# A change to a kernel

A Trainium2 kernel in raw Bass. Each change is traced through the code before it is run; then its result is given, and at the end why.

## The inputs

From the reference program:

~~~python
D_MODEL = 1024
BATCH = 1
SEQ = 512
DEPTH = 1
CHUNK = 64
Q_BLOCK = 128
SB_HEADS = 8
SB_HEAD_DIM = 64
DA_HEADS = 4
DA_HEAD_DIM = 64
SB_WIDTH = SB_HEADS * SB_HEAD_DIM
DA_WIDTH = DA_HEADS * 2 * DA_HEAD_DIM
IN_WIDTH = 3 * SB_WIDTH + 3 * DA_WIDTH
N_BRANCH = 2
ROPE_THETA = 500000.0
ROPE_DIM = DA_HEAD_DIM // 4
D_FF = ((8 * D_MODEL // 3 + 255) // 256) * 256
EPS = 1e-6
NEG_INF = -1e30
DEPTH_2 = 2
N_A_LAYERS = DEPTH_2 // 2
N_B_LAYERS = DEPTH_2 - N_A_LAYERS
CONV_WIDTH = 31
FOX_HEADS = 16
FOX_HEAD_DIM = D_MODEL // FOX_HEADS
MEM_LEN = 256
MEM_HEADS = 4
MEM_HEAD_DIM = D_MODEL // MEM_HEADS
D_FF_2 = 4 * D_MODEL
RMS_EPS = 1e-6
LN_EPS = 1e-5
_drawn_inputs = setup_inputs
def setup_inputs(seed=0):
    out = dict(first_inputs(seed))
    for name, value in second_inputs(seed + 1).items():
        if name != "x":
            out[name + "_2"] = value
    return out
def setup_inputs(seed=0):
    import zlib
    import numpy as np
    out = dict(_drawn_inputs(seed))
    spreads = {}
    factors = {'g_mix': 2.729,
     'g_q': 4.988,
     'g_k': 6.311,
     'lam_q1': 8.0,
     'lam_k2': 3.271,
     'g_sub': 5.567,
     'b_gate': 8.0,
     'g_ffn': 4.05,
     'norm_mix_g_2': 4.217,
     'norm_mem_g_2': 8.0,
     'norm_memsrc_g_2': 8.0,
     'conv_pw1_b_2': 8.0,
     'conv_dw_b_2': 5.806,
     'conv_ln_g_2': 3.746,
     'conv_ln_b_2': 8.0,
     'conv_pw2_b_2': 3.119,
     'kv_norm_g_2': 7.291,
     'norm_ff_g_2': 3.988}
    for name, (base, spread) in spreads.items():
        noise = np.random.default_rng([zlib.crc32(name.encode()), seed]).standard_normal(out[name].shape)
        drawn = base * np.exp(spread * noise) if base else spread * noise
        out[name] = __import__('jax').numpy.asarray(drawn.astype(out[name].dtype))
    for name, factor in factors.items():
        out[name] = (out[name] * factor).astype(out[name].dtype)
    return out
~~~

## The kernel

This version passes the check below. Parts that the changes do not touch are left out, as marked.

~~~python
from contextlib import ExitStack
import numpy as np
import concourse.bass as bass
from concourse import mybir
P = 128
T = 512
D = 1024
KD = D // P
QB = T // P
MEM = 256
MB = MEM // P
FF1 = 2816
# ... lines 13 to 15 left out
PAIRS = SBW // P
FOX_PAIRS = D // P
FOX_HEADS = 16
MEM_HEADS = 4
TAPS = 31
PE_TAPS = 5
# ... lines 22 to 28 stand in the diff
LAMBDA_INIT = 0.2
F32 = mybir.dt.float32
F32R = mybir.dt.float32r
BF16 = mybir.dt.bfloat16
U16 = mybir.dt.uint16
# ... lines 34 to 40 left out
COL = {}
# ... lines 42 to 47 left out
VEC_COLS = 4 * P
def bfloat16_bits(a):
    return (np.ascontiguousarray(a, np.float32).view(np.uint32) >> 16).astype(np.uint16)
def shape_constants():
# ... lines 52 to 59 left out
    before = (row < col).astype(np.float32)
    half_mean = (row // 64 == col // 64).astype(np.float32) / 64
    turn = np.zeros((P, P), np.float32)
    for base in (0, 64):
# ... lines 64 to 70 left out
    for base in (0, 64):
# ... lines 72 to 84 left out
class Units:
# ... lines 86 to 89 left out
    def take(self):
        self.n += 1
        return self.n - 1
    def count(self, n, each=1):
        if self.turn is None:
            return n * each
        return self.turn * (self.per * each) + n * each
    def loop(self, eng, turns, per):
        assert per % 2 == 0
        return _Loop(self, eng, turns, per)
class _Loop:
    def __init__(self, units, eng, turns, per):
        self.units, self.eng, self.turns, self.per = units, eng, turns, per
# ... lines 103 to 113 left out
TOTAL = 8 * PAIRS + 8 + 8 + 8 + 2 * FF1_TILES + 3 * 8 + 2 * KD + 8 + 2 * (16 + 8 * 2 * FF2_GROUPS) \
# ... lines 115 to 124 left out
def pick(x, i):
    if isinstance(i, int):
        return x[:, i]
    v = x[:, bass.ds(i, 1)]
    if len(v.shape) == 2:
        return v
    names = "abc"[:len(v.shape) - 2]
    return v.rearrange(f"p o {' '.join(names)} -> p (o {names[0]}) {' '.join(names[1:])}")
def span(x, start, size):
    return x[:, start:start + size] if isinstance(start, int) else x[:, bass.ds(start, size)]
def build(nc, A, out, stop=None):
    with ExitStack() as ctx:
# ... lines 137 to 140 left out
        HH = at("h_hi", 16, [P, KD, T], F32R)
        HL = at("h_lo", 32, [P, KD, T], F32R)
        RAW = at("raw", 48, [P, 2, KD, P])
        WH = at("w_hi", 56, [P, 2, KD, P], F32R)
        WL = at("w_lo", 64, [P, 2, KD, P], F32R)
        XN = at("x_rows", 80, [P, QB, D])
# ... lines 147 to 151 left out
        FH = at("f_hi", 80, [P, 8, T], F32R)
        FL = at("f_lo", 96, [P, 8, T], F32R)
        SG = at("f_gate", 112, [P, 2, T])
        F = at("f_full", 116, [P, 2, T])
# ... lines 156 to 205 left out
        RS = at("rs", 180, [P, T])
# ... lines 207 to 228 left out
        ST = at("stats", 199, [P, 64])
# ... lines 230 to 239 left out
        VEC = at("vec", 202.75, [P, VEC_COLS])
        SMALL = at("small", 204.75, [P, 64])
# ... lines 242 to 245 left out
        LAM, GSUB, FGB, EPSC, EPSL = (SMALL[:, i:i + 1] for i in range(5))
        BANKS = [ctx.enter_context(nc.psum_tensor(f"bank{i}", [P, 512], F32)) for i in range(8)]
        GB = BANKS[0:2]
        SBK = BANKS[2:6]
# ... lines 250 to 252 left out
        def sb_block(e, t):
            g, c = SB_IN[t]
            return sb_bank(e, g)[:, c:c + (t + 1) * P]
        def sb_part(x, g):
# ... lines 257 to 262 stand in the diff
            def __getattr__(self, name):
                if name not in self.made:
                    self.made[name] = ctx.enter_context(nc.semaphore(name))
                return self.made[name]
        s = Sems()
        raw_in = [s.raw_in0, s.raw_in1]
        bank_free = [s.bank_free0, s.bank_free1]
# ... lines 270 to 277 left out
        def _(sp):
            U = Units()
            def load(*halves):
                n = U.take()
                if n >= 2:
                    sp.wait_ge(s.w_lo, U.count(n - 1))
                for k0, src in halves:
                    k, c = src.shape[1], src.shape[2]
                    sp.dma_start(RAW[:, n % 2, k0:k0 + k, 0:c], src).then_inc(raw_in[n % 2], 16)
            def unit(w, col, k0=0, nk=KD, width=P):
                h = nk - 4
                c = slice(col, col + width) if isinstance(col, int) else bass.ds(col, width)
                load((0, w[:, k0:k0 + 4, c]), (4, w[:, k0 + 4:k0 + 4 + h, c]))
            def x_rows(half, done):
                for b in range(QB):
                    c = slice(half * T, (half + 1) * T)
                    sp.dma_start(XN[:, b, c], A["x"][0, b * P:(b + 1) * P, c]).then_inc(done, 16)
# ... lines 295 to 309 stand in the diff
            with U.loop(sp, PAIRS, 4) as i:
                heads(i, 3 * SBW, PAIRS)
            with U.loop(sp, 4, 2) as i:
                for j in range(2):
                    unit(w_gate, i * (2 * P) + (8 + j) * P)
# ... lines 315 to 323 left out
            def mem_load(slot, name, layer, m):
                c = slice(m * P, (m + 1) * P) if isinstance(m, int) else bass.ds(m * P, P)
                for k0 in (0, 4):
                    sp.dma_start(MW[slot][:, k0:k0 + 4, :], W[name][layer][:, k0:k0 + 4, c]).then_inc(mw_in[slot], 16)
# ... lines 328 to 385 left out
            for b in range(QB):
                sp.wait_ge(s.y_left, b + 1)
                sp.wait_ge(s.y_right, b + 1)
                sp.dma_start(out[0, b * P:(b + 1) * P, :], YR[:, b, :]).then_inc(s.y_out, 16)
            sp.wait_ge(s.y_out, 16 * QB)
        @block.gpsimd
        def _(pool):
            finals = [KD]
            def squares(x, ready, acc, width=T, done=None, tiles=KD):
# ... lines 395 to 403 left out
                last.then_inc(s.sumsq if done is None else done, 1)
            def last_squares():
                squares(X, lambda k: pool.wait_ge(s.x_final, finals[0] + k + 1), ACC, tiles=KD - 1)
            def x_squares():
                squares(X, lambda k: pool.wait_ge(s.x_final, finals[0] + k + 1), ACC)
# ... lines 409 to 415 stand in the diff
                .then_inc(s.first_in, 16)
            for i, t in enumerate((LATER, BEFORE, HALF_MEAN, TURN)):
                pool.dma_start(t[:], A["first"][:, i * P:(i + 1) * P]).then_inc(s.first_in, 16)
            pool.dma_start(COS[:], A["first"][:, 4 * P:4 * P + T]).then_inc(s.first_in, 16)
            pool.dma_start(SIN[:], A["first"][:, 4 * P + T:4 * P + 2 * T]).then_inc(s.first_in, 16)
            pool.dma_start(NAR[:].bitcast(U16), A["narrow"][:, 0:3 * P].rearrange("p (a b) -> p a b", b=P))\
                .then_inc(s.first_in, 16)
            pool.dma_start(UNSEEN[:].bitcast(U16), A["narrow"][:, 3 * P:4 * P]).then_inc(s.first_in, 16)
            pool.wait_ge(s.first_in, 16 * 13)
            def sb_masks(p):
                for i, (e, t) in enumerate((e, t) for e in range(2) for t in (0, 2, 1, 3)):
# ... lines 427 to 429 left out
                    pool.tensor_tensor(d, d, BEFORE[:], ALU.mult).then_inc(s.sb_spm, 1)
            def da_squares(n):
                for t, x in enumerate((QN, KN)):
                    pool.wait_ge(s.da_staged, n * 3 + (t + 1))
                    pool.tensor_tensor(SQD[:, t, :], x[:], x[:], ALU.mult).then_inc(s.da_sq, 1)
                for t, x in enumerate((QN, KN)):
                    pool.wait_ge(s.da_qn, n * 2 + (t + 1))
                    pool.tensor_tensor(RSD[t][:], x[:], COS[:], ALU.mult).then_inc(s.da_cos, 1)
# ... lines 438 to 442 left out
            pool.dma_start(MROWS[:], A["mem_2"][0].rearrange("(b p) d -> p b d", p=P)).then_inc(s.mem_in, 16)
            squares(MX, lambda k: pool.wait_ge(s.mem_cols, k // 2 + 1), ACCM, MEM, s.mem_sumsq)
            pool.wait_ge(s.mem_rs, 1)
            for k in range(KD):
                pool.tensor_tensor(MX[:, k, :], MX[:, k, :], RSM[:], ALU.mult).then_inc(s.mem_normed, 1)
            x_squares()
            for layer in range(2):
# ... lines 450 to 452 left out
                if layer == 0:
                    pool.dma_start(SEL[:].bitcast(U16), A["heads"].rearrange("p (h m) -> p h m", m=P)).then_inc(s.sel_in, 16)
                    pool.memset(CP[:], 0.0).then_inc(s.cp_zero, 1)
        @block.scalar
        def _(act):
            U = Units()
            norms, tiles = [1], [0]
            def split(v):
                act.wait_ge(raw_in[v % 2], U.count(2 * (v // 2 + 1), 16))
# ... lines 462 to 472 stand in the diff
                    evac(GB[n % 2], bank_free[n % 2])
            def norm(eps=EPSC, dst=None, src=TR):
                if dst is None:
                    act.wait_ge(s.ms, norms[0] + 1)
# ... lines 477 to 484 left out
                act.activation(dst[:], dst[:], ACT.Exp, scale=-0.5).then_inc(done, 1)
            finals = [0]
            def gained(m, gains):
                act.wait_ge(s.x_final, finals[0] + m + 1)
                for g, hi, _ in gains:
                    act.activation(pick(hi, m), pick(X, m), ACT.Identity, scale=span(VEC[:], m + g, 1))\
                        .then_inc(s.xg_hi, 1)
            def last_sums(gains, pieces=None):
                with U.loop(act, 4, 2) as i:
                    for j in range(2):
                        m = i * 2 + j
                        step(lambda bank, free: gained(m, gains), pieces(m) if pieces else ())
                finals[0] += KD
            def first_high(k):
# ... lines 499 to 508 stand in the diff
                act.wait_ge(s.xg_lo, k + 1)
                act.activation(X[:, k, :], X_BANKS[k][:], ACT.Copy).then_inc(s.x_final, 1)
            for k in range(4, 6):
                first_high(k)
            split(1)
            for k in range(6, KD):
# ... lines 515 to 531 stand in the diff
                    act.activation(dst[:].rearrange("p a b -> p (a b)"), src[:], ACT.Copy).then_inc(sem_out, 1)
                return f
            def sb_high(p):
                def oh():
                    act.wait_ge(s.sb_av, p * 2 + 2)
                    act.activation(pick(OAH, p), OB[:], ACT.Copy).then_inc(s.sb_oh, 1)
                return [] if p is None else [oh]
            def sb_constants():
                act.wait_ge(s.first_in, 16 * 13)
                act.activation(MINUS_FROM[:], LATER[:], ACT.Copy).then_inc(s.sb_hi, 1)
                act.activation(MINUS_ONES[:], ONES, ACT.Copy, scale=-1.0).then_inc(s.sb_hi, 1)
            def sb_split(p):
                def f():
                    act.wait_ge(s.sb_staged, p * 3 + 2)
                    if p >= 2:
                        act.wait_ge(s.sb_c, (p - 1) * 8)
                    act.activation(QH[p % 2][:], QN[:], ACT.Copy).then_inc(s.sb_hi, 1)
                    act.activation(KH[p % 2][:], KN[:], ACT.Copy).then_inc(s.sb_hi, 1)
                return f
# ... lines 551 to 564 left out
                    def f():
                        for g in range(3):
                            act.wait_ge(s.sb_spm, p * 8 + (4 * e + g + 2))
                            act.activation(sb_part(SPH[e], g), SP[e][g][:], ACT.Copy).then_inc(s.sb_sh, 1)
# ... lines 569 to 575 left out
            def da_pieces(n, prev):
# ... lines 577 to 583 left out
                def ex(b):
                    def f():
                        w = (b + 1) * P
                        act.wait_ge(s.da_nm, n * 4 + (b + 1))
                        for c, dst in enumerate((P1, P2)):
                            act.activation(dst[:, b % 2, 0:w], SBK[(2 * b + c) % 4][:, 0:w], ACT.Exp, scale=0.125,
                                           bias=ST[:, 8 * b + c:8 * b + c + 1],
                                           accum_out=ST[:, 8 * b + 2 + c:8 * b + 3 + c]).then_inc(s.da_exp, 1)
# ... lines 592 to 598 left out
                def f():
                    w = (b + 1) * P
                    act.wait_ge(s.da_tr, n * 4 + (b + 1))
                    act.activation(PT[:, b % 2, 0:w], TR[:, 0:w], ACT.Copy).then_inc(s.da_pt, 1)
                return f
            def squares(n):
                act.wait_ge(s.da_av, n * 4 + QB)
                for b in range(QB):
                    act.activation(ON[:, b, :], OB[:, b * P:(b + 1) * P], ACT.Square,
                                   accum_out=ST[:, 32 + b:33 + b])
            def root_log():
                act.activation(ST[:, 36:40], ST[:, 32:36], ACT.Ln, scale=1.0 / P, bias=EPSC)
            def root_exp():
                act.activation(ST[:, 40:44], ST[:, 36:40], ACT.Exp, scale=-0.5).then_inc(s.da_ro, 1)
            def da_late(n):
# ... lines 614 to 620 left out
                def oh():
                    act.wait_ge(s.da_g, n + 1)
                    act.activation(pick(OBH, n), DT2[:], ACT.Copy).then_inc(s.da_oh, 1)
                return [] if n is None else [da_pt(n, QB - 1), power, root, oh]
# ... lines 625 to 631 stand in the diff
            group([None] * 4, first[:1] + [sb_high(PAIRS - 1) + first[1]] + first[2:])
            with U.loop(act, PAIRS - 2, 4) as i:
                group([None] * 4, da_pieces(i + 1, i))
            group([None] * 4, da_pieces(PAIRS - 1, PAIRS - 2))
            group([None] * 4, [da_late(PAIRS - 1)[0:2], da_late(PAIRS - 1)[2:], [], []])
            act.wait_ge(s.gates_in, 1)
            with U.loop(act, 4, 2) as i:
                for j in range(2):
# ... lines 640 to 645 left out
                    def merged(bank, free):
                        act.wait_ge(s.mg_f, m + 1)
                        act.activation(pick(MGH, m), pick(GATES, m), ACT.Copy).then_inc(s.mg_hi, 1)
                    step(merged, [act.drain, sigmoids])
# ... lines 650 to 656 left out
            for tiles1 in (8, 8, 6):
                with U.loop(act, tiles1 // 2, 4) as i:
                    for j in range(2):
# ... lines 660 to 662 left out
                        def hidden(bank, free):
                            act.wait_ge(s.ff_full, i * 2 + (done + j + 1))
                            act.activation(pick(FH, i * 2 + j), F[:, j, :], ACT.Copy).then_inc(s.ff_hi, 1)
# ... lines 666 to 677 left out
            def memory_high(m):
                def f():
                    for layer in range(2):
                        act.activation(pick(MN[layer], m), pick(MX, m), ACT.Identity,
                                       scale=span(VEC[:], m + COL["norm_memsrc_g_2"] + KD * layer, 1)).then_inc(s.mn, 1)
# ... lines 683 to 772 left out
            relus = [0]
            def mlp(gains):
                for g in range(FF2_GROUPS):
                    with U.loop(act, 4, 2) as i:
                        for j in range(2):
                            n = relus[0]
                            def hidden(bank, free):
                                act.wait_ge(s.rl_full, i * 2 + (n + j + 1))
                                act.activation(pick(FH, i * 2 + j), F[:, j, :], ACT.Copy).then_inc(s.rl_hi, 1)
# ... lines 782 to 797 left out
            for layer in range(2):
# ... lines 799 to 823 left out
                    def f():
                        act.wait_ge(s.fx_staged, p * 3 + 2)
                        if not isinstance(p, int) or p > 0:
                            act.wait_ge(s.fx_s, p * 8)
                        act.activation(FQH[:], FQN[:], ACT.Copy).then_inc(s.fx_hi, 1)
                        act.activation(FKH[:], FKN[:], ACT.Copy).then_inc(s.fx_hi, 1)
                    return f
                def fox_pieces(p, prev, more=True):
                    def ex(x):
                        def f():
                            w = (x // 2 + 1) * P
                            act.wait_ge(s.fx_nm, p * 8 + (x + 1))
                            act.activation(FP[:, x % 2, 0:w], SBK[x % 4][:, 0:w], ACT.Exp, bias=ST[:, x:x + 1],
                                           accum_out=ST[:, 8 + x:9 + x]).then_inc(s.fx_exp, 1)
                        return f
                    def pt(x):
                        def f():
                            w = (x // 2 + 1) * P
                            act.wait_ge(s.fx_tr, p * 8 + (x + 1))
                            act.activation(FPT[:, x % 2, 0:w], TR[:, 0:w], ACT.Copy).then_inc(s.fx_pt, 1)
# ... lines 844 to 857 left out
            act.activation(ST[:, 40:44], TR[:, 0:QB], ACT.Sqrt, bias=EPSC).then_inc(s.y_rs, 1)
            act.wait_ge(s.y_turned, KD)
            act.wait_ge(s.y_rs, 2)
            for b in range(QB):
                act.activation(YR[:, b, T:D], SBK[b][:], ACT.Copy, scale=ST[:, 44 + b:45 + b]).then_inc(s.y_right, 1)
            assert U.n == TOTAL, (U.n, TOTAL)
        @block.vector
        def _(dve):
            U = Units()
            norms, tiles = [0], [0]
            def split(v):
# ... lines 869 to 884 stand in the diff
                norms[0] += 1
            def scaled(dst, scale=None, done=None, ready=None):
                def f(bank, free):
                    if ready is not None:
                        ready()
                    if scale is None:
                        dve.tensor_tensor(dst, bank[:], RS[:], ALU.mult).then_inc(free, 1)
                    else:
                        dve.scalar_tensor_tensor(out=dst, in0=bank[:], scalar=scale, in1=RS[:], op0=ALU.mult,
                                                 op1=ALU.mult).then_inc(free, 1)
# ... lines 895 to 898 left out
            def gained(m, gains, base):
                n = len(gains)
                for i, (g, hi, lo) in enumerate(gains):
                    dve.wait_ge(s.xg_hi, m * n + (base + i + 1))
                    dve.scalar_tensor_tensor(out=pick(lo, m), in0=pick(X, m), scalar=span(VEC[:], m + g, 1),
                                             in1=pick(hi, m).bitcast(F32), op0=ALU.mult, op1=ALU.subtract)\
                        .then_inc(s.xg_lo, 1)
            def group(evacs, pieces, between=((),) * 4):
                for j, e in enumerate(evacs):
                    step(e, pieces[j] if pieces else (), between[j])
            def first_low(k):
                g = COL["g_mix"] + k
                dve.wait_ge(s.xg_hi, k + 1)
                dve.scalar_tensor_tensor(out=HL[:, k, :], in0=X_BANKS[k][:], scalar=VEC[:, g:g + 1],
                                         in1=HH[:, k, :].bitcast(F32), op0=ALU.mult, op1=ALU.subtract)\
                    .then_inc(s.xg_lo, 1)
            def kept(k):
                dve.tensor_copy(X[:, k, :], X_BANKS[k][:]).then_inc(s.x_final, 1)
# ... lines 917 to 923 stand in the diff
            for k in range(6, KD):
                first_low(k)
# ... lines 926 to 931 stand in the diff
            last.then_inc(s.rs_diag, 1)
# ... lines 933 to 938 stand in the diff
            norms[0] += 1
            def sb_late(p):
                def ol():
                    dve.wait_ge(s.sb_oh, p + 1)
                    dve.tensor_tensor(pick(OAL, p), OB[:], pick(OAH, p).bitcast(F32), ALU.subtract)\
                        .then_inc(s.sb_out, 1)
                return [] if p is None else [ol]
            def sb_rest(p):
                def f():
                    for i, (full, hi, lo) in enumerate(((QN, QH, QL), (KN, KH, KL))):
                        dve.wait_ge(s.sb_hi, p * 2 + (i + 3))
                        dve.tensor_tensor(lo[p % 2][:], full[:], hi[p % 2][:].bitcast(F32), ALU.subtract)\
                            .then_inc(s.sb_cur, 1)
                return f
            def sb_pieces(p, prev, more=True):
                def softplus(e):
                    def f():
                        dve.wait_ge(s.sb_l, p * 2 + (e + 1))
                        for g in range(3):
                            dve.scalar_tensor_tensor(out=SP[e][g][:], in0=sb_bank(e, g), scalar=0.0,
                                                     in1=sb_part(T1[e], g), op0=ALU.max, op1=ALU.add)\
                                .then_inc(s.sb_sp, 1)
                    return f
                def low(e):
                    def f():
                        for g in range(3):
                            dve.wait_ge(s.sb_sh, p * 6 + (3 * e + g + 1))
                            dve.tensor_tensor(SPL[e][g][:], SP[e][g][:], sb_part(SPH[e], g).bitcast(F32),
                                              ALU.subtract).then_inc(s.sb_sl, 1)
# ... lines 968 to 987 left out
            def da_pieces(n, prev):
                def gained(t):
                    def f():
                        x = (QN, KN)[t]
                        g = COL[("g_q", "g_k")[t]]
                        dve.wait_ge(s.da_rs, n * 2 + (t + 1))
                        dve.scalar_tensor_tensor(out=x[:], in0=x[:], scalar=VEC[:, g:g + 1], in1=RSD[t][:],
                                                 op0=ALU.mult, op1=ALU.mult).then_inc(s.da_qn, 1)
                    return f
                def rope(t):
                    def f():
                        dve.wait_ge(s.da_rot, n * 2 + (t + 1))
                        dve.tensor_tensor(DT2[:], SBK[2 + t][:], SIN[:], ALU.mult)
                        dve.drain()
                        dve.wait_ge(s.da_cos, n * 2 + (t + 1))
                        dve.tensor_tensor((Q, K)[t][:], RSD[t][:], DT2[:], ALU.add).then_inc(s.da_cur, 1)
                        dve.drain()
# ... lines 1005 to 1033 left out
            def then(pieces, late):
                p, between = pieces
# ... lines 1036 to 1038 left out
            def staged(qn, kn, vn, sem, turned, scale=None):
                def ready():
                    if turned is not None:
                        dve.wait_ge(*turned)
                return [scaled(qn[:], scale, sem), scaled(kn[:], None, sem), scaled(vn[:], None, sem, ready)]
            def sb_evacs(g, turned):
                return staged(QN, KN, VN, s.sb_staged, turned, 0.125) + [gate(g)]
# ... lines 1046 to 1055 left out
            def lambda_one():
                dve.wait_ge(s.lam_exp, 1)
                dve.tensor_tensor(SMALL[0:1, 14:15], SMALL[0:1, 12:13], SMALL[0:1, 13:14], ALU.subtract)
                dve.drain()
                dve.tensor_scalar(SMALL[0:1, 15:16], SMALL[0:1, 14:15], LAMBDA_INIT, None, ALU.add)\
                    .then_inc(s.lam_one, 1)
# ... lines 1062 to 1068 stand in the diff
            group(da_evacs(1, (s.da_vt, 1)), *then(da_pieces(0, None), sb_late(PAIRS - 1)))
            with U.loop(dve, PAIRS - 2, 4) as i:
                group(da_evacs(i + 2, (s.da_vt, i + 2)), *da_pieces(i + 1, i))
            group([gate(8 + j) for j in range(4)], *da_pieces(PAIRS - 1, PAIRS - 2))
            group([gate(12 + j) for j in range(4)], [[], da_late(PAIRS - 1), [], []])
            dve.drain().then_inc(s.gates_in, 1)
            with U.loop(dve, 4, 2) as i:
                for j in range(2):
                    m = i * 2 + j
                    b2 = SBK[j]
                    def merged(bank, free):
# ... lines 1080 to 1082 left out
                        dve.tensor_tensor(c, c, b2[:], ALU.mult).then_inc(free, 1)
# ... lines 1084 to 1090 left out
            def residual(m, final, bias=None, gains=(), base=0):
                def f(bank, free):
                    x = pick(X, m)
                    if bias is None:
                        dve.tensor_tensor(x, bank[:], x, ALU.add).then_inc(free, 1)
                    else:
                        dve.scalar_tensor_tensor(out=x, in0=bank[:], scalar=span(VEC[:], m + bias, 1), in1=x,
# ... lines 1098 to 1104 stand in the diff
                highs[0] += KD * len(gains)
                if U.n + 8 == TOTAL:
                    for m in range(KD):
                        step(residual(m, final, bias, gains, base))
                        dve.tensor_scalar(YG[:, m, :], X[:, m, :],
                                          VEC[:, COL["final_norm_g_2"] + m:COL["final_norm_g_2"] + m + 1], None,
                                          ALU.mult).then_inc(s.y_gained, 1)
                    return
                with U.loop(dve, 4, 2) as i:
# ... lines 1114 to 1119 stand in the diff
            for tiles1 in (8, 8, 6):
                with U.loop(dve, tiles1 // 2, 4) as i:
                    for j in range(2):
                        def hidden(bank, free):
                            f = F[:, j, :]
                            dve.wait_ge(s.ff_gate, i * 2 + (done + j + 1))
                            dve.tensor_tensor(f, SG[:, j, :], bank[:], ALU.mult).then_inc(free, 1)
                            dve.drain()
                            dve.tensor_tensor(f, f, RS[:], ALU.mult).then_inc(s.ff_full, 1)
                            dve.drain()
                            dve.wait_ge(s.ff_hi, i * 2 + (done + j + 1))
                            dve.tensor_tensor(pick(FL, i * 2 + j), f, pick(FH, i * 2 + j).bitcast(F32),
                                              ALU.subtract).then_inc(s.ff_lo, 1)
# ... lines 1133 to 1177 left out
                    def f():
                        if prev is None:
                            return
                        if j == 0:
                            weights_of(prev)
                        taps(cut[j], cut[j + 1])
# ... lines 1184 to 1221 left out
            def memory_pieces(layer, n):
# ... lines 1223 to 1239 left out
                def ol():
                    for t, bank in enumerate((TR, SBK[3])):
                        dve.wait_ge(s.me_oh, 8 * layer + 2 * n + t + 1)
                        dve.tensor_tensor(OL[:, 2 * n + t, :], bank[:], OH[:, 2 * n + t, :].bitcast(F32),
                                          ALU.subtract).then_inc(s.me_out, 1)
                return [lambda: mx(0), lambda: mx(1), lambda: mx(2), lambda: mx(3), on, ol]
            def memory_attention(layer):
# ... lines 1247 to 1251 left out
                for n in range(3):
                    a = memory_pieces(layer, n)
                    step(q(2 * n + 2), late + a[0:3])
                    step(q(2 * n + 3), a[3:5])
                    late = a[5:]
                for f in late + memory_pieces(layer, 3):
                    f()
# ... lines 1259 to 1285 stand in the diff
                mlp([(COL["kv_norm_g_2"], HKH, HKL), (COL["norm_mix_g_2"] + KD, HH, HL)])
                normed()
                def forget(bank, free):
                    dve.tensor_tensor(LF[0:FOX_HEADS, 2, :], bank[0:FOX_HEADS, :], RS[0:FOX_HEADS, :], ALU.mult)\
                        .then_inc(free, 1)
# ... lines 1291 to 1296 left out
                def forget_rows():
                    dve.wait_ge(s.fg_turned, 1)
                    dve.tensor_scalar(LFT[:], TR[:, 0:QB * FOX_HEADS].rearrange("p (a b) -> p a b", b=FOX_HEADS), -1.0,
                                      None, ALU.mult).then_inc(s.fg_rows, 1)
# ... lines 1301 to 1315 left out
                    def f():
                        for i, (full, hi, lo) in enumerate(((FQN, FQH, FQL), (FKN, FKH, FKL))):
                            dve.wait_ge(s.fx_hi, p * 2 + (i + 1))
                            dve.tensor_tensor(lo[:], full[:], hi[:].bitcast(F32), ALU.subtract).then_inc(s.fx_cur, 1)
# ... lines 1320 to 1328 left out
                        def f():
                            w = (x // 2 + 1) * P
                            dve.wait_ge(s.fx_s, p * 8 + (x + 1))
                            dve.reduce_max(ST[:, 16 + x:17 + x], SBK[x % 4][:, 0:w], AX.X)
                            dve.drain()
                            dve.tensor_scalar(ST[:, x:x + 1], ST[:, 16 + x:17 + x], -1.0, None, ALU.mult)\
                                .then_inc(s.fx_nm, 1)
# ... lines 1336 to 1363 left out
            dve.reciprocal(ST[:, 44:48], ST[:, 40:44]).then_inc(s.y_rs, 1)
# ... lines 1365 to 1369 left out
            assert U.n == TOTAL, (U.n, TOTAL)
        @block.tensor
        def _(pe):
            U = Units()
# ... lines 1374 to 1384 stand in the diff
                for i, (k, other, hi, lo, start, stop) in enumerate(terms):
                    if ready is not None:
                        ready(i)
                    o = (bank if other is None else other[r])[:, 0:n]
                    pe.matmul(o, WH[:, r, k, :], hi, start=start, stop=False)
                    pe.matmul(o, WH[:, r, k, :], lo, start=False, stop=False)
                    last = pe.matmul(o, WL[:, r, k, :], hi, start=False, stop=stop)
                    if i == len(terms) - 1:
# ... lines 1393 to 1401 stand in the diff
                for j, u in enumerate(units):
                    mine = {k - 4 * j: v for k, v in hooks.items() if 4 * j - 0.5 <= k < 4 * j + 3.5}
                    u(mine)
            def mean_of(acc, done):
# ... lines 1406 to 1411 left out
            def first_unit(hi, lo, gains=1):
                base = lows[0]
                lows[0] += KD * gains
                full(hi, lo, lambda k: pe.wait_ge(s.xg_lo, base + k * gains + 1), {NORM_HOOK: [norm]})
# ... lines 1416 to 1422 stand in the diff
                return f
            def x_columns(k):
                for b in range(QB):
                    last = turn(X_BANKS[k][:, b * P:(b + 1) * P], XN[:, b, k * P:(k + 1) * P])
                last.then_inc(s.x_cols, 1)
            def rs_to_all():
# ... lines 1429 to 1438 left out
            def plain(ready=None):
                return lambda hooks: full(HH, HL, ready, hooks)
            def turned(src, sem_in, need, sem_out, dst=TR):
                def f():
                    pe.wait_ge(sem_in, need)
                    for b in range(QB):
                        last = turn(dst[:, b * P:(b + 1) * P], src[:, b * P:(b + 1) * P])
                    last.then_inc(sem_out, 1)
                return f
            def turned_o(src, sem_in, need, sem_out, dst=TR):
                def f():
                    pe.wait_ge(sem_in, need)
                    for b in range(QB):
                        last = turn(dst[:, b * P:(b + 1) * P], src[:, b, :])
                    last.then_inc(sem_out, 1)
# ... lines 1454 to 1470 left out
            def merged_hooks(*parts):
                hooks = {}
# ... lines 1473 to 1490 left out
                    def f():
                        pe.wait_ge(s.sb_cur, p * 2 + 2)
                        if p > 0:
                            pe.wait_ge(s.sb_x, (p - 1) * 6 + (2 if i == 0 else 6))
                        if i == 3:
                            pe.wait_ge(s.sb_z, p * 8 + 4)
                        scores(Z_ORDER[i], True)
# ... lines 1498 to 1543 left out
            def da_hooks(n, prev):
# ... lines 1545 to 1551 left out
                    def f():
                        pe.wait_ge(s.da_sq, n * 2 + (t + 1))
                        if t == 0 and isinstance(n, int) and n == 0:
                            pe.wait_ge(s.sb_x, PAIRS * 6)
                        pe.matmul(SBK[t][:], HALF_MEAN[:], SQD[:, t, :], start=True, stop=True).then_inc(s.da_ms, 1)
                    return f
                def rot(t):
                    def f():
                        pe.wait_ge(s.da_qn, n * 2 + (t + 1))
                        pe.matmul(SBK[2 + t][:], TURN[:], (QN, KN)[t][:], start=True, stop=True)\
                            .then_inc(s.da_rot, 1)
# ... lines 1563 to 1575 left out
                                .then_inc(s.da_s, 1)
                    return f
                mine = {0.5: [bd(0), bd(1)], 3.5: [rot(0)], 4: [rot(1)], 6: [sc(0)], 6.5: [sc(1)], 8.5: [sc(2)],
                        9.5: [vt], 10.5: [sc(3)], 11.5: [da_tr(n, 0)], 12.5: [da_av(n, 0), da_tr(n, 1)],
# ... lines 1580 to 1588 stand in the diff
                group([plain()] * 4, sb_hooks(p, p - 1 if p > 0 else None))
            group([plain()] * 4, merged_hooks(da_hooks(0, None), sb_late(PAIRS - 1)))
            with U.loop(pe, PAIRS - 2, 4) as i:
                group([plain()] * 4, da_hooks(i + 1, i))
# ... lines 1593 to 1603 left out
                def f():
                    pe.wait_ge(s.y_gained, k + 1)
                    if k == 4:
                        pe.wait_ge(s.y_copied, QB)
                    for b in range(QB):
                        last = turn(SBK[b][:, k % 4 * P:(k % 4 + 1) * P], YG[:, k, b * P:(b + 1) * P])
                    last.then_inc(s.y_turned, 1)
# ... lines 1611 to 1623 left out
            def square_behind(hi, lo, sem, base, hooks, early):
# ... lines 1625 to 1631 left out
                hooks = dict(hooks)
# ... lines 1633 to 1810 left out
            def memory_attention(layer):
                first_unit(HH, HL)
                hooks = {}
# ... lines 1814 to 1819 left out
                hooks = {h * 0.5: fs for h, fs in memory_hooks(layer, 3, 0).items()}
                square_behind(OH, OL, s.me_out, 8 * layer, hooks, 6)
            relus = [0]
            def mlp():
                for g in range(FF2_GROUPS):
                    turns = 4
# ... lines 1826 to 1832 stand in the diff
                    square(FH, FL, s.rl_lo, relus[0])
                    relus[0] += 8
            for layer in range(2):
                memory_attention(layer)
# ... lines 1837 to 1853 left out
                def fox_hooks(p, prev):
# ... lines 1855 to 1899 left out
                    hooks = {}
# ... lines 1901 to 1920 left out
                hooks = {h * 0.55: fs for h, fs in fox_hooks(FOX_PAIRS - 1, FOX_PAIRS - 2).items()}
# ... lines 1922 to 1947 left out
~~~

## The check

Each version is built for the chip and then run in the instruction-level simulator with its race detector on. The run must end, and the outputs must be finite and agree with the reference within bounds. A version can fail by a data race, a semaphore race, a deadlock, NaN or inf, wrong values, a read of memory that it has not written, or a refusal by the build. The simulator fills memory that was never written with NaN and refuses most reads of bytes that still belong to an earlier tile.

## Change 1, to the kernel above

~~~diff
--- before.py
+++ after.py
@@ -22,7 +22,7 @@
 PAD = TAPS - 1
 FOX_STEP, FOX_TR, FOX_AV = 1.0, 1.5, 3.0
 PE_TAPS_LAST = 14
-NORM_HOOK = 2.5
+NORM_HOOK = 2
 EPS = 1e-6
 LN_EPS = 1e-5
 NEG = -1e30
@@ -257,6 +257,7 @@
             c, w = SB_PARTS[g]
             return x[:, c:c + w]
         X_BANKS = SBK + [OB, TR] + SBK[0:2]
+        FIRST_BANKS = [GB[0], GB[1], SBK[2], GB[1]]
         class Sems:
             def __init__(self):
                 self.made = {}
@@ -295,15 +296,19 @@
             always = A["always"].rearrange("p (a b) -> p a b", b=P)
             sp.dma_start(CON[:, 0:1, :], always[:, 0:1, :]).then_inc(s.con_in, 16)
             x_rows(0, s.x_in)
-            sp.dma_start(VEC[:], A["vectors"]).then_inc(s.vec_in, 16)
+            sp.dma_start(VEC[:, 0:P], A["vectors"][:, 0:P]).then_inc(s.vec_in, 16)
             w_in, w_gate = W["w_in"][0], W["w_gate"][0]
             def heads(p, first, gate, started=0):
                 for j in range(started, 3):
                     unit(w_in, p * P + (first + j * SBW))
                 unit(w_gate, p * P + gate * P)
-            unit(w_in, 0)
+            U.take()
+            sp.dma_start(RAW[:, 0, 0:4, :], w_in[:, 0:4, 0:P]).then_inc(s.raw_first, 16)
+            for k in (4, 6):
+                sp.dma_start(RAW[:, 0, k:k + 2, :], w_in[:, k:k + 2, 0:P]).then_inc(raw_in[0], 16)
             x_rows(1, s.x_right_in)
             sp.dma_start(CON[:, 1:4, :], always[:, 1:4, :]).then_inc(s.x_right_in, 16)
+            sp.dma_start(VEC[:, P:VEC_COLS], A["vectors"][:, P:VEC_COLS]).then_inc(s.x_right_in, 16)
             heads(0, 0, 0, 1)
             with U.loop(sp, PAIRS - 1, 4) as i:
                 heads(i + 1, 0, 0)
@@ -409,7 +414,7 @@
                 finals[0] += KD
             for col, value in ((EPSC, EPS), (EPSL, LN_EPS)):
                 pool.memset(col, value).then_inc(s.eps, 1)
-            pool.wait_ge(s.x_right_in, 16 * (QB + 1))
+            pool.wait_ge(s.x_right_in, 16 * (QB + 2))
             for i, name in enumerate(("lam_q1", "lam_k1", "lam_q2", "lam_k2")):
                 pool.dma_start(LAMS[0:1, i, :], A[name]).then_inc(s.first_in, 16)
             pool.dma_start(SMALL[0:FOX_HEADS, 2:3], A["fgate_b_2"].rearrange("(h o) -> h o", o=1))\
@@ -462,11 +467,11 @@
                 if v >= 2:
                     act.wait_ge(s.unit_done, U.count(v - 1))
                 act.activation(WH[:, v % 2], RAW[:, v % 2], ACT.Copy).then_inc(s.w_hi, 1)
-            def step(evac, before=()):
+            def step(evac, before=(), split_done=False):
                 for piece in before:
                     piece()
                 n = U.take()
-                if n + 2 < TOTAL:
+                if n + 2 < TOTAL and not split_done:
                     split(n + 2)
                 act.wait_ge(s.unit_done, U.count(n + 1))
                 if evac is not None:
@@ -499,10 +504,15 @@
                 act.wait_ge(s.x_cols, k + 1)
                 act.activation(HH[:, k, :], X_BANKS[k][:], ACT.Identity,
                                scale=VEC[:, COL["g_mix"] + k:COL["g_mix"] + k + 1]).then_inc(s.xg_hi, 1)
+            act.wait_ge(s.eps, 2)
+            act.activation(ST[:, 36:37], EPSC, ACT.Identity, scale=EPSL)
             act.wait_ge(s.vec_in, 16)
             for k in range(2):
                 first_high(k)
-            split(0)
+            act.wait_ge(s.raw_first, 16)
+            act.activation(WH[:, 0, 0:4], RAW[:, 0, 0:4], ACT.Copy).then_inc(s.half_hi, 1)
+            act.wait_ge(raw_in[0], 32)
+            act.activation(WH[:, 0, 4:KD], RAW[:, 0, 4:KD], ACT.Copy).then_inc(s.w_hi, 1)
             for k in range(2, 4):
                 first_high(k)
             for k in range(2):
@@ -515,17 +525,19 @@
                 first_high(k)
             finals[0] += KD
             act.wait_ge(s.x_in, 16 * QB)
-            act.wait_ge(s.x_right_in, 16 * (QB + 1))
+            act.wait_ge(s.x_right_in, 16 * (QB + 2))
             for b in range(QB):
-                last = act.activation(XN[:, b, :], XN[:, b, :], ACT.Square, accum_out=ST[:, b:b + 1])
-            act.wait_ge(s.eps, 2)
+                act.activation(XN[:, b, :], XN[:, b, :], ACT.Square, accum_out=ST[:, b:b + 1])
+                if b == 1:
+                    split(2)
             act.drain()
             act.activation(ST[:, 8:12], ST[:, 0:4], ACT.Ln, scale=1.0 / D, bias=EPSC)
             act.drain()
             act.activation(ST[:, 12:16], ST[:, 8:12], ACT.Exp, scale=-0.5).then_inc(s.sumsq, 1)
-            def group(evacs, pieces):
+            split(3)
+            def group(evacs, pieces, splits_done=0):
                 for j, e in enumerate(evacs):
-                    step(e, pieces[j] if pieces else ())
+                    step(e, pieces[j] if pieces else (), j < splits_done)
             def turned_v(dst, sem_in, sem_out, n, src=TR):
                 def f():
                     act.wait_ge(sem_in, n + 1)
@@ -625,7 +637,7 @@
             def lambda_exp():
                 act.wait_ge(s.lam_dots, 1)
                 act.activation(SMALL[0:1, 12:14], SMALL[0:1, 10:12], ACT.Exp).then_inc(s.lam_exp, 1)
-            group([None] * 4, [[], [], [lambda_exp, sb_constants], [sb_split(0)]])
+            group([None] * 4, [[], [], [lambda_exp, sb_constants], [sb_split(0)]], splits_done=2)
             for p in range(PAIRS):
                 group([None] * 4, sb_pieces(p, p - 1 if p > 0 else None, p + 1 < PAIRS))
             first = da_pieces(0, None)
@@ -869,16 +881,16 @@
                 dve.wait_ge(s.w_hi, U.count(v + 1))
                 dve.tensor_tensor(WL[:, v % 2], RAW[:, v % 2], WH[:, v % 2].bitcast(F32), ALU.subtract)\
                     .then_inc(s.w_lo, 1)
-            def step(evac, before=(), between=()):
+            def step(evac, before=(), between=(), bank=None, split_done=False):
                 for piece in before:
                     piece()
                 n = U.take()
                 if evac is not None:
                     dve.wait_ge(s.unit_done, U.count(n + 1))
-                    evac(GB[n % 2], bank_free[n % 2])
+                    evac(GB[n % 2] if bank is None else bank, bank_free[n % 2])
                 for piece in between:
                     piece()
-                if n + 2 < TOTAL:
+                if n + 2 < TOTAL and not split_done:
                     split(n + 2)
             def normed():
                 dve.wait_ge(s.rs, norms[0] + 1)
@@ -917,7 +929,12 @@
             dve.wait_ge(s.vec_in, 16)
             for k in range(2):
                 first_low(k)
-            split(0)
+            dve.wait_ge(s.half_hi, 1)
+            dve.tensor_tensor(WL[:, 0, 0:4], RAW[:, 0, 0:4], WH[:, 0, 0:4].bitcast(F32), ALU.subtract)\
+                .then_inc(s.half_lo, 1)
+            dve.wait_ge(s.w_hi, 1)
+            dve.tensor_tensor(WL[:, 0, 4:KD], RAW[:, 0, 4:KD], WH[:, 0, 4:KD].bitcast(F32), ALU.subtract)\
+                .then_inc(s.w_lo, 1)
             for k in range(2, 6):
                 first_low(k)
             split(1)
@@ -926,6 +943,7 @@
             for k in (5, 2, 3, 4):
                 kept(k)
             highs[0] += KD
+            split(2)
             dve.wait_ge(s.sumsq, 1)
             for b in range(QB):
                 last = dve.tensor_scalar(DIAG_RS[:, b, :], IDENT, ST[:, 12 + b:13 + b], None, ALU.mult)
@@ -933,6 +951,7 @@
             for k in (6, 7):
                 kept(k)
             dve.tensor_scalar(GSUB, VEC[:, COL["g_sub"]:COL["g_sub"] + 1], 1.0 - LAMBDA_INIT, None, ALU.mult)
+            split(3)
             dve.wait_ge(s.ms, 1)
             dve.tensor_copy(RS[:], TR[:]).then_inc(s.rs, 1)
             dve.drain()
@@ -1062,7 +1081,9 @@
             def lambda_all():
                 dve.wait_ge(s.lam_all, 1)
                 dve.tensor_copy(LAM, OB[:, 0:1]).then_inc(s.lam_copied, 1)
-            group(sb_evacs(0, None), [[], [lambda_dots], [lambda_one], [lambda_all, sb_rest(0)]])
+            for j, (evac, pieces) in enumerate(zip(sb_evacs(0, None),
+                                                   ([lambda_dots], [], [lambda_one], [lambda_all, sb_rest(0)]))):
+                step(evac, pieces, bank=FIRST_BANKS[j], split_done=j < 2)
             for p in range(PAIRS - 1):
                 group(sb_evacs(p + 1, (s.sb_vt, p + 1)), *sb_pieces(p, p - 1 if p > 0 else None))
             group(da_evacs(0, (s.sb_vt, PAIRS)), *sb_pieces(PAIRS - 1, PAIRS - 2, False))
@@ -1098,7 +1119,6 @@
                                                  op0=ALU.add, op1=ALU.add).then_inc(free, 1)
                     if final:
                         dve.drain().then_inc(s.x_final, 1)
-                        gained(m, gains, base)
                 return f
             def to_stream(final=True, bias=None, gains=(), pieces=None):
                 base = highs[0]
@@ -1114,6 +1134,7 @@
                     for j in range(2):
                         m = i * 2 + j
                         step(residual(m, final, bias, gains, base), pieces(m) if pieces else ())
+                        gained(m, gains, base)
             to_stream(gains=[(COL["g_ffn"], HH, HL)])
             normed()
             done = 0
@@ -1259,27 +1280,37 @@
             relus = [0]
             def mlp(gains):
                 for g in range(FF2_GROUPS):
-                    with U.loop(dve, 4, 2) as i:
+                    def hidden(j, tile):
+                        n = relus[0]
+                        def f(bank, free):
+                            x, f = SG[:, j, :], F[:, j, :]
+                            dve.tensor_tensor(x, bank[:], RS[:], ALU.mult).then_inc(free, 1)
+                            dve.drain()
+                            dve.scalar_tensor_tensor(out=f, in0=x, scalar=0.0, in1=x, op0=ALU.max, op1=ALU.mult)\
+                                .then_inc(s.rl_full, 1)
+                            dve.drain()
+                            dve.wait_ge(s.rl_hi, tile + (n + 1))
+                            dve.tensor_tensor(pick(FL, tile), f, pick(FH, tile).bitcast(F32), ALU.subtract)\
+                                .then_inc(s.rl_lo, 1)
+                        return f
+                    turns = 4
+                    if g == 0:
+                        split(U.n + 2)
+                        normed()
+                        step(hidden(0, 0), split_done=True)
+                        step(hidden(1, 1))
+                        step(hidden(0, 2), bank=SBK[0])
+                        step(hidden(1, 3))
+                        turns = 2
+                    with U.loop(dve, turns, 2) as i:
                         for j in range(2):
-                            n = relus[0]
-                            def hidden(bank, free):
-                                x, f = SG[:, j, :], F[:, j, :]
-                                dve.tensor_tensor(x, bank[:], RS[:], ALU.mult).then_inc(free, 1)
-                                dve.drain()
-                                dve.scalar_tensor_tensor(out=f, in0=x, scalar=0.0, in1=x, op0=ALU.max, op1=ALU.mult)\
-                                    .then_inc(s.rl_full, 1)
-                                dve.drain()
-                                dve.wait_ge(s.rl_hi, i * 2 + (n + j + 1))
-                                dve.tensor_tensor(pick(FL, i * 2 + j), f, pick(FH, i * 2 + j).bitcast(F32),
-                                                  ALU.subtract).then_inc(s.rl_lo, 1)
-                            step(hidden)
+                            step(hidden(j, i * 2 + (8 - 2 * turns + j)))
                     relus[0] += 8
                     last = g == FF2_GROUPS - 1
                     to_stream(final=last, gains=gains if last else ())
             for layer in range(2):
                 memory_attention(layer)
                 to_stream(gains=[(COL["norm_ff_g_2"] + KD * layer, HH, HL)])
-                normed()
                 if layer == 1:
                     mlp(())
                     break
@@ -1374,11 +1405,14 @@
             norms = [1]
             def turn(dst, src, ident=None):
                 return pe.transpose(dst, src, IDENT if ident is None else ident)
-            def unit(terms, ready=None, hooks=None, n=T):
+            def unit(terms, ready=None, hooks=None, n=T, spare=None):
                 u = U.take()
                 r, bank = u % 2, GB[u % 2]
-                pe.wait_ge(s.w_lo, U.count(u + 1))
-                if u >= 2:
+                if u > 0:
+                    pe.wait_ge(s.w_lo, U.count(u + 1))
+                if spare is not None:
+                    bank = spare
+                elif u >= 2:
                     v = u // 2
                     pe.wait_ge(bank_free[r], v if U.turn is None else U.turn * (U.per // 2) + v)
                 hooks = hooks or {}
@@ -1393,9 +1427,9 @@
                         last.then_inc(s.unit_done, 1)
                     for f in hooks.get((i - 1) / 2, ()):
                         f()
-            def full(hi, lo, ready=None, hooks=None, n=T, nk=KD):
+            def full(hi, lo, ready=None, hooks=None, n=T, nk=KD, spare=None):
                 unit([(k, None, hi[:, k, :], lo[:, k, :], k == 0, k == nk - 1) for k in range(nk)],
-                     ready, hooks, n)
+                     ready, hooks, n, spare)
             def after(sem, base):
                 return lambda k: pe.wait_ge(sem, base + k + 1)
             def group(units, hooks):
@@ -1416,7 +1450,7 @@
             pe.wait_ge(s.con_in, 16)
             def x_turned(k):
                 def f():
-                    pe.wait_ge(s.x_right_in, 16 * (QB + 1))
+                    pe.wait_ge(s.x_right_in, 16 * (QB + 2))
                     if k >= 6:
                         pe.wait_ge(s.x_final, k - 5)
                     x_columns(k)
@@ -1580,9 +1614,17 @@
                         13.5: [da_av(n, 1)], 14: [da_tr(n, 2)]}
                 return merged_hooks(mine, da_late(prev)) if prev is not None else mine
             lows[0] += KD
-            full(HH, HL, lambda k: pe.wait_ge(s.xg_lo, k + 1),
-                 {0: [x_turned(4), x_turned(5)], 1: [x_turned(6), x_turned(7)]})
-            group([plain()] * 3, {3: [rs_to_all], 9: [lambda_to_all]})
+            def first_ready(k):
+                if k == 0:
+                    pe.wait_ge(s.half_lo, 1)
+                if k == 4:
+                    pe.wait_ge(s.w_lo, 1)
+                pe.wait_ge(s.xg_lo, k + 1)
+            full(HH, HL, first_ready, {0: [x_turned(4), x_turned(5)], 1: [x_turned(6), x_turned(7)]})
+            full(HH, HL)
+            pe.wait_ge(s.x_final, 6)
+            full(HH, HL, hooks={0.5: [rs_to_all]}, spare=FIRST_BANKS[2])
+            full(HH, HL, hooks={1: [lambda_to_all]})
             pe.wait_ge(s.lam_copied, 1)
             pe.wait_ge(s.first_in, 16 * 13)
             for p in range(PAIRS):
@@ -1826,7 +1868,9 @@
                     if g == 0:
                         first_unit(HH, HL)
                         full(HH, HL)
-                        turns = 3
+                        full(HH, HL, spare=SBK[0])
+                        full(HH, HL)
+                        turns = 2
                     with U.loop(pe, turns, 2):
                         full(HH, HL)
                         full(HH, HL)
~~~

### Trace

1. Hunks in order.
- `NORM_HOOK` 2.5 to 2; new `FIRST_BANKS` = GB0, GB1, SBK2, GB1.
- SP: VEC in two DMAs (`vec_in`, `x_right_in`); unit 0 in three (`raw_first`, `raw_in[0]` twice).
- Pool: `x_right_in` bound becomes 16*(QB+2).
- Act: `step` gains `split_done`; a warming Identity into ST[:,36:37]; unit 0 split in halves (`half_hi`, `w_hi`); `split(2)` among the squares, `split(3)` after `sumsq`; `splits_done=2`.
- DVE: `step` gains `bank` and `split_done`; halves (`half_lo`, `w_lo`); `split(2)`, `split(3)` early; `lambda_dots` one step earlier; `gained` leaves `residual` for the line after `step`; `mlp` peels four tiles, with SBK0 for tile 2 and `normed()` inside.
- PE: `spare`; no entry `w_lo` wait at unit 0; `first_ready`; `rs_to_all` moves to unit 2; `mlp` uses `spare=SBK[0]`, turns 2.

2. DMA counts. `x_right_in` receives QB=4 row loads, CON[1:4] and the VEC rest: 6*16 = 96 = 16*(QB+2). The Pool, Act and PE waits shown all say that. `raw_in[0]` for unit 0 gets 2*16 = 32, the value Act waits for; the first half has its own `raw_first`. For v=2, `U.count(2*(v//2+1),16)` = 64, two more loads. Load 2 waits `w_lo` >= 1, so it cannot add to the 32 early. No different DMAs can meet the 32.

3. Is any VEC column read before it lands? `first_high` and `first_low` read `COL["g_mix"]+k` after `vec_in`. The numbers in COL are left out, so g_mix lying in the first 128 columns is not shown. `g_sub` is read by DVE after `dve.wait_ge(s.sumsq, 1)`, and Act increments `sumsq` only after `x_right_in` 96, so either half serves it. Act's later reads follow its own wait of 96.

4. Warming instruction. `act.wait_ge(s.eps, 2)` covers both Pool memsets, so EPSC and EPSL are written. The output ST[:,36:37] is rewritten by Act in `root_log`. The removed later `eps` wait is replaced by this earlier one on the same engine, ahead of the Ln bias. Closed.

5. Unit 0 halves. Act writes WH[:,0,0:4], `half_hi` 1; DVE then writes WL[:,0,0:4], `half_lo` 1; PE waits `half_lo` at k=0 and `w_lo` 1 at k=4. WH is covered transitively. `if u > 0` drops only the entry wait for unit 0; `U.n` carries on as the base inside loops, so looped units keep theirs. RAW slot 0 is refilled after `w_lo` 1, whose DVE instruction follows the half-one read in DVE's queue; the Trainium skill calls VectorE strict FIFO. Could PE's hook starve Act? `x_turned(4)` sits after i=1 and needs `xg_lo` 2 plus `half_lo`, both issued before Act needs `x_cols` 5. No cycle.

6. Early splits. Act `split(2)` waits `unit_done` 1. Unit 0 needs `xg_lo` 8, fed by Act's eighth `xg_hi`, already issued. DVE `split(2)` waits `w_hi` 3, which implies PE is finished with WL slot 0. Act then does the remaining squares, drain, Ln, drain, Exp (`sumsq`), then `split(3)` on `unit_done` 2. Unit 1 needs only `w_lo` 2 and no longer holds `rs_to_all`, so it ends. DVE: `sumsq`, DIAG_RS (`rs_diag`), kept 6 and 7, `split(3)` on `w_hi` 4, then `ms`. PE unit 2 needs `w_lo` 3 and gives `ms` at hook 0.5, that is i=2. No engine waits on a later item of its own. `splits_done=2` and `j < 2` skip exactly units 2 and 3; step 2 splits unit 4 on both.

7. Is SBK2 free when unit 2 writes it? X_BANKS[2] is SBK2. PE waits `x_final` 6. Act's increments are kept 0 and 1; DVE's are 5, 2, 3, 4, then 6, 7. Could DVE's six reach 6 without Act? DVE begins kept after `first_low(7)`, which needs X_BANKS[7] turned, and `x_turned(7)` waits `x_final` 2, which only Act can have supplied. So 6 means Act's two plus 5, 2, 3, 4. SBK2 is read out, and so is TR, which `rs_to_all` overwrites. No bank conflict.

8. Evacuation of the first four. DVE step 2 reads SBK2 and increments `bank_free0`, making 2. Unit 3 (v=1) waits `bank_free1` 1, from step 1. Unit 4 (v=2) waits `bank_free0` 2, covering GB0. The next scores wait `sb_cur` 2, issued by `sb_rest(0)` in DVE step 3, after the SBK2 read. OB, written by `lambda_to_all`, was emptied by kept(4).

9. Lambda chain: `lambda_dots` in DVE step 0; Act step 2 `lambda_exp`; DVE step 2 `lambda_one` before its `unit_done` 3; PE unit 3 hook 1; DVE step 3 `lambda_all`. Act reaches step 2 after `unit_done` 2. `sb_rest(0)` waits `sb_hi` 3 and 4: two from the constants, two from `sb_split(0)`, which needs `sb_staged` 2 from DVE steps 0 and 1. Closed.

10. `gained` after `step`. Now `split(n+2)` stands between `x_final` and the `xg_hi` wait. Act's `step` splits n+2 before its own `gained`, and from PE that split needs only `unit_done` n+1, already seen by DVE. So DVE's split returns, then Act waits `x_final`, already raised. Counts `m*n + base+i+1` are unchanged. With `final=False`, the printed mlp call passes empty gains, so the now unconditional call does nothing. The U.n+8 == TOTAL branch no longer calls it; that is `mlp(())`, also empty.

11. mlp. `to_stream` leaves units up to U.n+1 split; `split(U.n + 2)` is the next one, and `split_done=True` on the first step prevents a repeat. Act performs that split in its step 0, after its norm, which needs PE's `ms` and not DVE's `normed`. The removed `normed()` reappears at g==0, once per layer. Tiles 0, 1, 2, 3 then `i*2 + (8-4+j)`: first trip 4, 5; last 6, 7. `rl_hi` waits tile+n+1 match Act's loop of 8. PE counts 4 + 2*2 = 8 units. F slot 0 is rewritten for tile 2 after DVE waited `rl_hi` for tile 0.

12. SBK0 as spare in mlp. Earlier readers are attention code on Act and DVE. `first_unit` on PE waits all eight `xg_lo`, which follow Act's `xg_hi` and DVE's earlier work in their queues, so those reads are done. The write is drained by DVE step 2 through `bank_free[n % 2]`. PE's unit 4 of the group waits the same semaphore, `bank_free[r]`, at v=u//2, which includes that evacuation, so later writers come after it.

13. `NORM_HOOK` 2 fires at i=5 rather than 6. The norm still depends on sums fed by `x_final`; the remaining `xg_lo` come from Act and DVE without PE's help. The body of `norm` is left out; nothing printed makes a cycle.

14. Weighing. No fault follows from the printed lines. The riskiest new access is unit 2's write into SBK2, closed by `pe.wait_ge(s.x_final, 6)` together with the ordering of Act's two increments. The remaining doubt lies in left-out lines: the COL layout and unseen users of `residual`. The forecast is a pass.

Verdict before the run: it passes the check (chance of passing: 88 in 100).

### Result

The version passed the check.

## Why change 1 passed

A near version failed with a data race:

~~~text
PsumBankConflict: PSUM bank conflict (core 0): DVE READ(bank5) and the earlier PE WRITE(bank5) both use PSUM bank 5, partitions 0-31, and nothing orders them: the earlier instruction is PE instruction #148 and engine DVE is only synchronized with PE instructions through #133.
Prior Instruction I-8378 :  PE Matmult out=[dt.float32@bank5_set:[[512, 128], [1, 128]]] in=[dt.float32r@m_a_q_hi0_154_set+33152:[[512, 64], [1, 128]], dt.float32r@m_a_k_lo0_160_set+33152:[[512, 64], [1, 128]]] start_tensor_calc=False stop_tensor_calc=True tile_size=(64, 128) tile_position=(64, 0)  update:S[sb_z]++1
[cut]
~~~

From that version to this one:

~~~diff
--- before.py
+++ after.py
@@ -258,5 +258,5 @@
             return x[:, c:c + w]
         X_BANKS = SBK + [OB, TR] + SBK[0:2]
-        FIRST_BANKS = [GB[0], GB[1], SBK[2], SBK[3]]
+        FIRST_BANKS = [GB[0], GB[1], SBK[2], GB[1]]
         class Sems:
             def __init__(self):
@@ -1083,5 +1083,5 @@
                 dve.tensor_copy(LAM, OB[:, 0:1]).then_inc(s.lam_copied, 1)
             for j, (evac, pieces) in enumerate(zip(sb_evacs(0, None),
-                                                   ([], [lambda_dots], [lambda_one], [lambda_all, sb_rest(0)]))):
+                                                   ([lambda_dots], [], [lambda_one], [lambda_all, sb_rest(0)]))):
                 step(evac, pieces, bank=FIRST_BANKS[j], split_done=j < 2)
             for p in range(PAIRS - 1):
@@ -1625,5 +1625,5 @@
             pe.wait_ge(s.x_final, 6)
             full(HH, HL, hooks={0.5: [rs_to_all]}, spare=FIRST_BANKS[2])
-            full(HH, HL, hooks={1: [lambda_to_all]}, spare=FIRST_BANKS[3])
+            full(HH, HL, hooks={1: [lambda_to_all]})
             pe.wait_ge(s.lam_copied, 1)
             pe.wait_ge(s.first_in, 16 * 13)
~~~

Unit 3 is the easiest place to break. DVE's last step runs `[lambda_all, sb_rest(0)]` before its own evacuation. `lambda_all` raises `lam_copied`, and `sb_rest(0)` brings `sb_cur` to 2. PE's first scores wait for `sb_cur` at `p * 2 + 2`, so they can start while DVE has yet to read unit 3's bank.

The near version put unit 3 in `SBK[3]`. `SBK = BANKS[2:6]`, so that is bank 5, the bank in the message: PE #148, a matmul on `q_hi0` and `k_lo0` raising `sb_z`, against a DVE read, with DVE synchronized only through #133. The read is likely step 3's gate evacuation; the message does not name that instruction.

Here `FIRST_BANKS` ends in `GB[1]` and the PE call has no `spare`. Unit 3 therefore takes `GB[1]` after `bank_free[1]` reaches 1, and GB[1]'s next writer, unit 5, needs 2, given by step 3's evacuation. Unit 2 may stay in `SBK[2]`, because DVE reads it in step 2, before `sb_rest(0)` in its FIFO.

The deciding rule, from the message and the Trainium skill's PSUM page, is that two engines on one bank and quadrant must be ordered. Moving `lambda_dots` likely only affects timing; not run alone.

On a chip. No chip run of this version is shown, and a pass in the simulator leaves that open.

The trace in hindsight. The forecast was right. Step 8 decided it: scores wait for `sb_cur` 2, issued after the SBK2 read. It gave unit 3's `bank_free1` wait but did not set step 3's evacuation against the scores that `sb_rest(0)` has already released, which is where the near version failed. Step 14 ranked unit 2's write into SBK2 as riskiest instead; its closing by `x_final` 6 is sound. Steps 3, 11 and 13 rested partly on left-out lines: the `COL` layout, the place of Act's norm in `mlp`, and the body of `norm`. The pass settles these doubts for the simulator's run only.

To carry over. When a matmul result is moved to a spare PSUM bank, check whether the reader signals the next user of that bank, in pieces run before its evacuation, before it has read the result.
